# A change to a kernel

A Trainium2 kernel in raw Bass. Each change is traced through the code before it is run; then its result is given, and at the end why.

## The inputs

From the reference program:

~~~python
D_MODEL = 1024
BATCH = 1
SEQ = 512
DEPTH = 1
N_MEM = 256
RMS_EPS = 1e-6
GN_EPS = 1e-5
ATT_HEADS = 8
ATT_HEAD_DIM = 64
ATT_WIDTH = ATT_HEADS * ATT_HEAD_DIM
ROT_DIM = ATT_HEAD_DIM // 4
ROPE_THETA = 500000.0
DILATED_PATTERNS = ((128, 1), (512, 4), (2048, 16))
RET_HEADS = 4
RET_HEAD_DIM = 128
RET_WIDTH = RET_HEADS * RET_HEAD_DIM
RET_CHUNK = 128
RET_ROPE_THETA = 10000.0
MIX_WIDTH = ATT_WIDTH + RET_WIDTH
IN_PROJ_WIDTH = 3 * ATT_WIDTH + 4 * RET_WIDTH
XATT_HEADS = 4
XATT_HEAD_DIM = D_MODEL // XATT_HEADS
FFN_HIDDEN = -(-(8 * D_MODEL) // (3 * 256)) * 256
DEPTH_2 = 2
HEAD_DIM = 64
LRU_WIDTH = D_MODEL // 2
LRU_BLOCKS = LRU_WIDTH // HEAD_DIM
SB_HEADS = D_MODEL // 256
FOX_HEADS = D_MODEL // 256
SB_WIDTH = SB_HEADS * HEAD_DIM
FOX_WIDTH = FOX_HEADS * HEAD_DIM
D_MIX = LRU_WIDTH + SB_WIDTH + FOX_WIDTH
CONV_WIDTH = 4
LRU_C = 8.0
D_FF = 2816
Q_BLOCK = 128
N_SUB = 3
EPS = 1e-6
N_IN = sum(SPLIT_SIZES)
_drawn_inputs = setup_inputs
def setup_inputs(seed=0):
    out = dict(first_inputs(seed))
    for name, value in second_inputs(seed + 1).items():
        if name != "x":
            out[name + "_2"] = value
    return out
def setup_inputs(seed=0):
    import zlib
    import numpy as np
    out = dict(_drawn_inputs(seed))
    spreads = {}
    factors = {'b_ada_2': 2.966,
     'b_fgate_2': 47.184,
     'conv_b_2': 5.288,
     'b_rgate_2': 63.413,
     'b_igate_2': 24.999,
     'g_qk_2': 5.613}
    for name, (base, spread) in spreads.items():
        noise = np.random.default_rng([zlib.crc32(name.encode()), seed]).standard_normal(out[name].shape)
        drawn = base * np.exp(spread * noise) if base else spread * noise
        out[name] = __import__('jax').numpy.asarray(drawn.astype(out[name].dtype))
    for name, factor in factors.items():
        out[name] = (out[name] * factor).astype(out[name].dtype)
    return out
~~~

## The kernel

This version passes the check below. Parts that the changes do not touch are left out, as marked.

~~~python
from collections import deque
from contextlib import ExitStack
import numpy as np
import concourse.bass as bass
from concourse import mybir
F32 = mybir.dt.float32
F32R = mybir.dt.float32r
ALU = mybir.AluOpType
ACT = mybir.ActivationFunctionType
AX = mybir.AxisListType
D = 1024
S = 512
KT = 8
TT = 4
NMEM = 256
FF = 2816
HALF = 11
# ... lines 18 to 20 left out
C_ID, C_TRI, C_NT, C_NONE, C_SADD, C_CADD, C_SMUL, C_PA, C_PR, C_SEL, C_ONE = (
    0, 128, 640, 768, 896, 1024, 1152, 1280, 1408, 1536, 1538)
CB_W = 1540
# ... lines 24 to 50 left out
    for at, dim, theta, width in ((0, 16, 500000.0, 64), (2, 128, 10000.0, 128)):
# ... lines 52 to 69 left out
def op_transpose(e, *a, **k):
# ... lines 71 to 73 left out
def op_tensor_tensor(e, *a, **k):
    return e.tensor_tensor(*a, **k)
def op_tensor_scalar(e, *a, **k):
    return e.tensor_scalar(*a, **k)
def op_scalar_tensor_tensor(e, *a, **k):
    return e.scalar_tensor_tensor(*a, **k)
def op_tensor_tensor_scan(e, *a, **k):
    return e.tensor_tensor_scan(*a, **k)
def op_tensor_tensor_reduce(e, *a, **k):
    return e.tensor_tensor_reduce(*a, **k)
def op_tensor_reduce(e, *a, **k):
    return e.tensor_reduce(*a, **k)
def op_tensor_copy(e, *a, **k):
    return e.tensor_copy(*a, **k)
def op_reciprocal(e, *a, **k):
# ... lines 89 to 94 stand in the diff
    def __init__(self):
        self.todo = {e: [] for e in ("sp", "pe", "act", "dve", "pool")}
        self.count = {}
        self.clock = dict.fromkeys(("sp", "pe", "act", "dve", "pool", "dma"), 0.0)
        self.done = {}
    @staticmethod
# ... lines 101 to 106 stand in the diff
            return max(n, 64) * (4 if args[1].dtype == F32 else 1) / 2400
        if op is op_transpose:
            return 0.06
        if engine == "act":
            return 0.19 + n / 1200
        if op is op_reciprocal:
            n *= 6
        elif op is op_tensor_tensor_scan:
            n *= 2
        return 0.07 + n / 960
    def put(self, engine, op, after, sem, by, args, kw):
        flat = []
        stack = list(after)
        while stack:
# ... lines 121 to 123 left out
            elif t is not None:
                flat.append(t)
        if sem is not None:
            self.count[sem] = self.count.get(sem, 0) + by
        self.todo[engine].append((op, args, kw, flat, sem, by))
        unit = "dma" if op is op_dma_start else engine
        start = max([self.clock[unit]] + [self.done.get(t, 0.0) + 0.1 for t in flat])
        self.clock[unit] = start + self.price(engine, op, args, kw)
        if sem is not None:
            self.done[(sem, self.count[sem])] = self.clock[unit] + (2.0 if unit == "dma" else 0.0)
        return (sem, self.count[sem]) if sem is not None else None
    def pe(self, op, after, *args, mark=False, **kw):
# ... lines 136 to 141 stand in the diff
        return self.put("pool", op, after, "pool", 1, args, kw)
    def dma(self, sem, op, after, *args, engine="sp", **kw):
        return self.put(engine, op, after, sem, 16, args, kw)
    def when(self, need):
        if need is None:
            return 0.0
        if isinstance(need, list):
            return max([0.0] + [self.when(x) for x in need])
        return self.done.get(need, 0.0) + 0.1
    def last(self, *engines):
        return [(e, self.count[e]) for e in engines if self.count.get(e)]
    def run(self, name, engine, sems):
        seen = {}
        for op, args, kw, after, sem, by in self.todo[name]:
            need = {}
            for s, v in after:
                need[s] = max(need.get(s, 0), v)
            for s in sorted(need):
                if seen.get(s, 0) < need[s]:
                    engine.wait_ge(sems[s], need[s])
                    seen[s] = need[s]
            ins = op(engine, *args, **kw)
            if sem is not None:
                ins.then_inc(sems[sem], by)
def build(nc, I, out):
    Q = Queues()
    base = (nc.sbuf_base + 127) // 128 * 128
    TB = 2048
    def at(name, off_bytes, shape, dt=F32):
        return nc.alloc_sbuf_tensor_at(name, shape, dt, offset=base + off_bytes)
    X = at("X", 0, [128, KT, S])
    HH = at("HH", 8 * TB, [128, KT, S], F32R)
    HL = at("HL", 16 * TB, [128, KT, S], F32R)
    NS, NW, SLAB = 3, 3, 2048
    WS = at("WS", 24 * TB, [128, NS, SLAB])
    WH = at("WH", 36 * TB, [128, NW, SLAB], F32R)
    WL = at("WL", 48 * TB, [128, NW, SLAB], F32R)
# ... lines 179 to 184 left out
    CB = const("CB", [128, CB_W])
    ACC = const("ACC", [128, 512])
    PC = const("PC", [128, 340])
# ... lines 188 to 190 left out
    NSM = 6
    SD = const("SD", [128, NSM, 16])
    RC = const("RC", [128, NSM, 16])
    CC = const("CC", [128, 8])
    CS = const("CS", [128, 8])
    EPS = const("EPS", [128, 4])
    SM = const("SM", [128, 4, 4])
    LAM = const("LAM", [128, 4, 4])
    FG = const("FG", [128, 6, 16])
    BF = const("BF", [128, 4])
    R0 = 66
    def region(name, t, shape, dt=F32):
        n = 4 * int(np.prod(shape[1:]))
        assert (R0 + t) * TB + n <= 103 * TB
        return at(name, int((R0 + t) * TB), shape, dt)
    SQ = region("SQ", 33, [128, 2, S])
    TM = region("TM", 35, [128, 2, S])
# ... lines 208 to 220 left out
    MH = region("MH", 0, [128, KT, NMEM], F32R)
    ML = region("ML", 4, [128, KT, NMEM], F32R)
# ... lines 223 to 229 left out
    GH = region("GH", 0, [128, HALF, S], F32R)
    GL = region("GL", 11, [128, HALF, S], F32R)
    Y1 = region("Y1", 22, [128, KT, S])
    SG = region("SG", 30, [128, 2, S])
    FXQ = region("FXQ", 0, [128, 2, S])
    FXK = region("FXK", 2, [128, 2, S])
    FXV = region("FXV", 4, [128, TT, 256])
    SBQ = region("SBQ", 6, [128, 2, S])
    SBK = region("SBK", 8, [128, 2, S])
    SBV = region("SBV", 10, [128, TT, 256])
    LA = region("LA", 12, [128, 4, S])
# ... lines 241 to 255 stand in the diff
    ring = deque([0, 1, 2, 3])
    held = set()
    def take(hold=False):
        b = next(x for x in ring if x not in held)
        ring.remove(b)
        ring.append(b)
        if hold:
            held.add(b)
        return b
    def let_go(b, tok):
        free[b] = tok
        held.discard(b)
    ident = CB[:, C_ID:C_ID + 128]
    def f(ap):
        return ap.bitcast(F32)
    def mm(out_, l, r, start, stop, *after, mark=False, skip=False):
        return Q.pe(op_matmul, (*after,), out_, l, r, start=start, stop=stop, skip_group_check=skip, mark=mark)
# ... lines 273 to 279 left out
    class Task:
# ... lines 281 to 284 left out
        def step(self):
            try:
                self.need = next(self.gen)
                self.steps += 1
            except StopIteration:
                self.over = True
    class Window:
        def __init__(self, gens, width, gate=None):
# ... lines 293 to 304 left out
        def step(self):
            best = min(self.options(), key=lambda x: x[0])
            t = best[1]
            if t is None:
                t = Task(self.rest.popleft())
                self.live.append(t)
                self.begun += 1
            t.step()
            if t.over:
                self.live.remove(t)
            self.over = not self.rest and not self.live
    chains = {}
    def chain(name, work):
        chains.setdefault(name, deque()).append(work if isinstance(work, Window) else Task(work))
    def best():
        for c in chains.values():
            while c and c[0].over:
                c.popleft()
        live = [(c[0].at(), n) for n, c in chains.items() if c]
        return min(live) if live else (None, None)
    def pump(most=3):
        for _ in range(most):
# ... lines 327 to 333 left out
    def drain(*names):
        while True:
            at_, name = best()
            if name is None or (names and not any(chains.get(n) for n in names)):
                return
            assert at_ < BLOCKED
            chains[name][0].step()
    def run(gen):
        for _ in gen:
            pump()
    items = []
    def w_cols(w, c0, n, kt=KT):
        v = w.rearrange("(k p) c -> p k c", p=128)
        items.append(("w", v[:, 0:kt, c0:c0 + n], (kt, n)))
# ... lines 348 to 361 left out
    def plan():
        w_in = I["w_in"][0]
        for c in range(14):
            w_cols(w_in, c * 256, 256)
        for c in range(4):
            w_cols(I["w_out"][0], c * 256, 256)
        for c in range(8):
            w_cols(I["w_kv_mem"][0], c * 256, 256)
        for c in range(4):
            w_cols(I["w_q_mem"][0], c * 256, 256)
        for c in range(4):
            w_cols(I["w_o_mem"][0], c * 256, 256)
        plan_ffn(I["w_gate_up"][0], I["w_down"][0])
# ... lines 375 to 382 stand in the diff
            plan_ffn(I["w_ffn_up_2"][l, 1], I["w_ffn_down_2"][l, 1])
    plan()
    weights = items
    items = []
    ada = []
    for l in range(2):
        v = I["w_ada_2"][l].rearrange("(p k) n -> p k n", k=8)
        for n in range(18):
            for kh in range(2):
                ada.append(("ada", v[:, 4 * kh:4 * kh + 4, n * 512:(n + 1) * 512], (l, n, kh)))
# ... lines 393 to 407 left out
    def emit_dma():
# ... lines 409 to 412 left out
        kind, src, dims = order[i]
# ... lines 414 to 440 left out
        yield [x[2] for x in pend]
        flush_ada()
    def emit_use():
        i = pos["use"]
        pos["use"] += 1
        kind, src, dims = order[i]
# ... lines 447 to 462 left out
        else:
# ... lines 464 to 467 left out
            hi = Q.act(op_activation, (ws_in[s], wh_free[h],), WH[:, h, 0:n], WS[:, s, 0:n], ACT.Copy)
            lo = Q.dve(op_tensor_tensor, (ws_in[s], hi, wh_free[h],), WL[:, h, 0:n], WS[:, s, 0:n], f(WH[:, h, 0:n]), ALU.subtract)
# ... lines 470 to 475 left out
    def next_slab():
# ... lines 477 to 482 left out
        kind, _, dims = weights[i]
        h = i % NW
        n = int(np.prod(dims))
        if kind == "w2":
            vh = WH[:, h, 0:n].rearrange("p (k t c) -> p k t c", k=dims[0], t=2)
            vl = WL[:, h, 0:n].rearrange("p (k t c) -> p k t c", k=dims[0], t=2)
        else:
            vh = WH[:, h, 0:n].rearrange("p (k c) -> p k c", k=dims[0])
            vl = WL[:, h, 0:n].rearrange("p (k c) -> p k c", k=dims[0])
        return i, vh, vl, ready[i]
    def done_slab(i, tok):
        wh_free[i % NW] = tok
    def mm3_w(out_, wh, wl, xh, xl, start, stop, *after, mark=False, skip=False):
        mm(out_, wh, xh, start, False, *after, skip=skip)
        mm(out_, wh, xl, False, False, skip=skip)
        return mm(out_, wl, xh, False, stop, mark=mark, skip=skip)
    def mm3_x(out_, xh, xl, wh, wl, start, stop, *after, mark=False):
# ... lines 500 to 512 stand in the diff
            if last:
                let_go(banks[m], evac(m0 + m, PB[banks[m]][:, 0:ntok], t))
                done_slab(i, t)
            if c % unit == unit - 1:
                yield
    def proj_tm(ntok, xh, xl, xt, evac):
        i, vh, vl, wt = next_slab()
        for b2 in range(ntok // 2):
            b = take(True)
            for u in range(2):
                j = 2 * b2 + u
                for k in range(KT):
                    t = mm3_x(PB[b][:, u * 256:(u + 1) * 256], xh[:, k, j * 128:(j + 1) * 128],
                              xl[:, k, j * 128:(j + 1) * 128], vh[:, k, :], vl[:, k, :],
                              k == 0, k == KT - 1, wt, xt[k], free[b] if k == 0 and u == 0 else None,
                              mark=(k == KT - 1))
# ... lines 529 to 532 left out
    small = [0]
    def stat(tile, b, sel, ng, first, tok, col=0, ntok=TT, last=True):
        for j in range(ntok):
            t = mm(PB[b][:, col + j * ng:col + (j + 1) * ng], tile[:, j * 128:(j + 1) * 128], sel,
                   first and j == 0, last and j == ntok - 1, tok, cb_in,
                   free[b] if first and j == 0 else None, mark=(j == ntok - 1), skip=True)
        return t
    def root(b, n, scale, eps, tok):
        s = small[0] % NSM
        small[0] += 1
        a = Q.act(op_activation, (tok, eps_tok, Q.last("dve"),), SD[:, s, 0:n], PB[b][:, 0:n], ACT.Sqrt, bias=EPS[:, eps:eps + 1],
                                         scale=scale)
        free[b] = a
        r = Q.dve(op_reciprocal, (a, Q.last("pe"),), RC[:, s, 0:n], SD[:, s, 0:n])
        return s, r
    def spread(b, s, ng, tok, ntok=TT):
        w = 128 // ng
        for j in range(ntok):
            for g in range(ng):
                c = j * ng + g
                t = mm(PB[b][g * w:(g + 1) * w, j * 128:(j + 1) * 128], RC[:, s, c:c + 1].to_broadcast([128, w]),
                       ident, True, True, tok, free[b] if j == 0 else None,
                       mark=(j == ntok - 1 and g == ng - 1))
        return t
    one = CB[:, C_ONE:C_ONE + 1]
    x_tok = [None] * KT
    sq_free = [None, None]
    h_tok = [None] * KT
    sqn = [0]
    def square(src, tok):
        i = sqn[0] % 2
        sqn[0] += 1
        t = Q.act(op_activation, (tok, sq_free[i],), SQ[:, i, :], src, ACT.Square)
        return i, t
# ... lines 567 to 575 left out
        sq_free[i] = u
# ... lines 577 to 594 left out
    def rms_h(tok, a_col, s_col, par, sb=6, rb=5):
        s, r = root(sb, TT, 1.0 / D, 0, tok)
        yield r
        rt = spread(rb, s, 1, r)
        yield from make_h(a_col, s_col, rb, rt, par)
    def split_into(k, src, tok):
        hi = Q.act(op_activation, (tok,), HH[:, k, :], src, ACT.Copy)
        lo = Q.dve(op_tensor_tensor, (tok, hi,), HL[:, k, :], src, f(HH[:, k, :]), ALU.subtract)
        h_tok[k] = [hi, lo]
# ... lines 604 to 623 left out
    P2 = {}
# ... lines 625 to 644 left out
    for _ in range(NS):
# ... lines 646 to 648 left out
    eps_tok = Q.dve(op_memset, (), EPS[:, 2:3], 1.0)
# ... lines 650 to 659 left out
        st = add_stat(i, t, 6, m == 0, m == KT - 1)
    widths = [(0, 0, 64), (1, 64, 66), (2, 130, 66), (3, 196, 72), (4, 268, 72)]
    b = 4
    for tl, c0, w in widths:
        t = Q.pe(op_transpose, (pr_tok, z_tok, cb_in, free[4],), PB[4][:, 0:128], PR[:, tl, :], ident, mark=True)
        pc_tok = free[4] = Q.dve(op_tensor_copy, (t,), PC[:, c0:c0 + w], PB[4][:, 0:w])
    cs_tok = Q.act(op_activation, (cc_in,), CS[:, :], CC[:, :], ACT.Silu)
    def col(c):
        return PC[:, c:c + 1]
# ... lines 669 to 671 left out
    drain()
    rp = {}
# ... lines 674 to 701 left out
    def tm_out(dst, c, key):
        def evac(b2, ps, t):
            tk = Q.act(op_activation, (t,), dst[:, 2 * b2:2 * b2 + 2, c * 256:(c + 1) * 256], ps, ACT.Copy)
            rp[key, c, b2] = tk
            return tk
        return evac
    for c in range(2):
        run(proj_tm(TT, HH, HL, h_tok, tm_out(AV, c, "av")))
    pump(3)
    sm_free = [None] * 4
    def soft_attention(items, score, n_of, ss, pt, finish, ptb, shift=0):
        ssf = [None] * len(ss)
        ptf = [None] * len(pt)
        over = set()
# ... lines 716 to 728 stand in the diff
        return [item(it, h, i) for it, (h, i) in enumerate(items)]
    def norm_rows(sstile, sm, n, tok):
        r = Q.dve(op_reciprocal, (tok,), sm[:, 3:4], sm[:, 2:3])
        return Q.dve(op_tensor_scalar, (tok, r,), sstile[:, 0:n], sstile[:, 0:n], sm[:, 3:4], None, ALU.mult)
    def dil_score(h, i, sb, sst, sm, f1):
        n = 128 * (i + 1)
        po, m = 64 * (h % 2), h // 2
        t = mm(PB[sb][:, 0:n], AQ[po:po + 64, m, i * 128:(i + 1) * 128], AK[po:po + 64, m, 0:n], True, True,
               rp["aq", m], rp["ak", m], free[sb], mark=True)
        a = Q.dve(op_tensor_tensor_reduce, (t, msk_in, f1), out=sst[:, 0:n], in0=PB[sb][:, 0:n], in1=MSK[:, 512 - n:512], scale=0.125, scalar=-3e38,
            op0=ALU.add, op1=ALU.max, accum_out=sm[:, 0:1])
        free[sb] = a
        g = Q.dve(op_tensor_scalar, (a,), sm[:, 1:2], sm[:, 0:1], -1.0, None, ALU.mult)
        x = Q.act(op_activation, (g,), sst[:, 0:n], sst[:, 0:n], ACT.Exp, bias=sm[:, 1:2],
                                         accum_out=sm[:, 2:3])
        return norm_rows(sst, sm, n, x)
    an = {}
    def att_norm(m, src, gain, key, dst=None):
        i, t = square(src[:, m, :], an[key, m])
        yield t
        u = stat(SQ[:, i, :], 6, CB[:, C_SEL:C_SEL + 2], 2, True, t)
        sq_free[i] = u
        s, r = root(6, 2 * TT, 1.0 / 64, 0, u)
        yield r
        rt = spread(6, s, 2, r)
        an[key, m] = free[6] = Q.dve(op_scalar_tensor_tensor, (rt, t, pc_tok, Q.last("dve"),), out=src[:, m, :], in0=src[:, m, :], scalar=gain, in1=PB[6][:, :], op0=ALU.mult, op1=ALU.mult)
        yield
    def head_pair_finish(v, vkeys, dst, key):
        def finish(h, i, ptt, tok, blocks):
            po, m = 64 * (h % 2), h // 2
            for j in range(blocks):
                t = mm(PB[7][po:po + 64, i * 128:(i + 1) * 128], v[:, j, h * 64:(h + 1) * 64],
                       ptt[:, j * 128:(j + 1) * 128], j == 0, j == blocks - 1, tok,
                       [rp[k] for k in vkeys(h)], free[7] if h % 2 == 0 and i == TT - 1 else None,
                       mark=(j == blocks - 1))
            if h % 2 == 1 and i == 0:
                an[key, m] = free[7] = Q.act(op_activation, (t,), dst[:, m, :], PB[7][:, :], ACT.Copy)
            return t
        return finish
# ... lines 768 to 778 left out
    drain("rope")
# ... lines 780 to 791 left out
        ssf = [None, None]
# ... lines 793 to 815 left out
        free[6] = c
        yield c
        rt = spread(6, s, 1, c)
# ... lines 819 to 822 left out
        sq_free[i] = u
        s, r = root(6, TT, 1.0 / 128, 1, u)
        yield r
        rt = spread(6, s, 1, r)
# ... lines 827 to 839 left out
        run(proj_fm(2, HH, HL, h_tok, rg_out, False, m0=2 * c))
# ... lines 841 to 843 left out
    drain()
# ... lines 845 to 857 left out
        rt = spread(5, s, 1, r)
        last = None
# ... lines 860 to 884 left out
        sq_free[0] = sq_free[1] = t
# ... lines 886 to 908 left out
    drain()
# ... lines 910 to 920 left out
        run(proj_fm(2, MH, ML, mem_tok, km_out, False, ntok=NMEM, m0=2 * c))
    for c in range(4):
        run(proj_tm(2, MH, ML, mem_tok, vm_out(c)))
    drain()
# ... lines 925 to 936 left out
        free[sb] = x
# ... lines 938 to 956 left out
    drain()
# ... lines 958 to 966 left out
    drain()
    chain("s", post(Y, "post_mem_g", gcol("pre_ffn_g"), None, pc_tok, sqs))
    drain()
# ... lines 970 to 1039 left out
    drain()
    flush_ada()
    def mod_cols(l):
        g0 = P2["g_norm", l]
# ... lines 1044 to 1054 left out
    def s2(l, j):
# ... lines 1056 to 1058 left out
    def x_add(j, toks):
        def evac(m, ps, t, whole=True):
            x_tok[m] = Q.dve(op_scalar_tensor_tensor, (t, x_tok[m]), out=X[:, m, :], in0=ps, scalar=g2(j)(m),
                             in1=X[:, m, :], op0=ALU.mult, op1=ALU.add)
            if whole:
                toks.append(x_tok[m])
            return x_tok[m]
        return evac
    def ffn2(j, want):
        sqs, xt = [], []
        ev = x_add(j, xt)
        if want:
            chain("w", watch(lambda m: X[:, m, :], xt, sqs, 4))
        run(ffn(lambda half, m, ps, t: ev(m, ps, t, whole=half == 1)))
        drain()
        return sqs
    mt = mod_cols(0)
    chain("s", post(Y1, "post_ffn_g", a2(0), s2(0, 0), mt, sqs))
    drain()
# ... lines 1078 to 1137 stand in the diff
            def evac(b2, ps, t):
# ... lines 1139 to 1171 stand in the diff
            lx[m] = Q.act(op_activation, (t, w_done,), LA[:, m, :], ps, ACT.Copy)
            return lx[m]
        def conv(m):
            t = Q.act(op_activation, (lx[m], w_done, pc_tok), LB[:, m, :], LA[:, m, :], ACT.Identity,
                      bias=col(cbias + m), scale=col(cw + 12 + m))
            for s_ in range(1, 4):
                t = Q.dve(op_scalar_tensor_tensor, (t,), out=LB[:, m, s_:S], in0=LA[:, m, 0:S - s_],
                          scalar=col(cw + (3 - s_) * 4 + m), in1=LB[:, m, s_:S], op0=ALU.mult, op1=ALU.add)
            lx["u", m] = t
        def lru():
# ... lines 1182 to 1187 stand in the diff
                    bk = take()
                    t = mm(PB[bk][:, :], BD[:, g, m, :], LB[:, m, :], True, True, bd_in, bz, lx["u", m],
                           free[bk], mark=True)
                    lx[g, m] = free[bk] = Q.act(op_activation, (t, w_done), dst[:, m, :], PB[bk][:, :], ACT.Sigmoid,
                                                bias=col(P2[bias, l] + m))
            gates.append(Q.last("pe"))
# ... lines 1194 to 1204 stand in the diff
                lx["m", m] = Q.dve(op_scalar_tensor_tensor, (a_, lx["t", m]), out=LA[:, m, :], in0=LA[:, m, :],
                                   scalar=1.0, in1=LC[:, m, :], op0=ALU.add, op1=ALU.mult)
                if m % 2:
                    yield None
            for m in range(4):
                lx["r", m] = Q.act(op_activation, (lx["m", m],), LA[:, m, :], LA[:, m, :], ACT.Sqrt)
            yield None
            for m in range(4):
# ... lines 1213 to 1218 stand in the diff
            st_free, w_free, sp_free = [None, None], [None, None], [None]
            spt = {}
# ... lines 1221 to 1237 stand in the diff
                                      CB[:, C_SMUL:C_SMUL + 128], ALU.mult)
                yield v
                mm(PB[bk][:, 0:128], ident, CB[:, C_SADD:C_SADD + 128], False, False, v, skip=True)
                t = mm(PB[bk][:, 0:n], CB[:, C_NT:C_NT + 128], SP[:, o:o + n], False, j == 3, v,
                       mark=(j == 3), skip=True)
                for j2 in range(j + 1, TT):
                    n2 = S - 128 * j2
# ... lines 1245 to 1314 stand in the diff
        if l:
            mt = mod_cols(1)
            chain("s", rms_h(sqs[-1], a2(0), s2(1, 0), mt))
            drain()
        sqs = ffn2(0, True)
        chain("s", rms_h(sqs[-1], a2(1), s2(l, 1), mt))
        drain()
        sqs = mixer2(l)
        chain("s", rms_h(sqs[-1], a2(2), s2(l, 2), mt))
        drain()
        sqs = ffn2(2, l == 0)
    for j in range(TT):
# ... lines 1327 to 1340 left out
    with ExitStack() as ctx:
        sems = {name: ctx.enter_context(nc.semaphore("s_" + name)) for name in Q.count}
        block = ctx.enter_context(nc.Block())
        @block.sync
        def _(e):
            Q.run("sp", e, sems)
            e.wait_ge(sems["out"], out_tok[1])
        @block.gpsimd
        def _(e):
            Q.run("pool", e, sems)
        @block.scalar
        def _(e):
            Q.run("act", e, sems)
        @block.vector
        def _(e):
            Q.run("dve", e, sems)
        @block.tensor
        def _(e):
            Q.run("pe", e, sems)
# ... lines 1360 to 1379 left out
~~~

## The check

Each version is built for the chip and then run in the instruction-level simulator with its race detector on. The run must end, and the outputs must be finite and agree with the reference within bounds. A version can fail by a data race, a semaphore race, a deadlock, NaN or inf, wrong values, a read of memory that it has not written, or a refusal by the build. The simulator fills memory that was never written with NaN and refuses most reads of bytes that still belong to an earlier tile.

## Change 1, to the kernel above

~~~diff
--- before.py
+++ after.py
@@ -89,6 +89,8 @@
     return e.reciprocal(*a, **k)
 def op_memset(e, *a, **k):
     return e.memset(*a, **k)
+def op_preload(e, name):
+    return e.preload_act_table_set(name)
 def op_dma_start(e, *a, **k):
     return e.dma_start(*a, **k)
 class Queues:
@@ -101,6 +103,8 @@
     def price(engine, op, args, kw):
         if op is op_dma_start:
             return int(np.prod(args[0].shape)) * 4 / 350e3
+        if op is op_preload:
+            return 1.3
         out = kw["out"] if "out" in kw else args[0]
         n = int(np.prod(out.shape[1:]))
         if op is op_matmul:
@@ -136,6 +140,8 @@
         return self.put("pe", op, after, "pe" if mark else None, 1, args, kw)
     def act(self, op, after, *args, **kw):
         return self.put("act", op, after, "act", 1, args, kw)
+    def table(self, name):
+        self.put("act", op_preload, (), None, 0, (name,), {})
     def dve(self, op, after, *args, **kw):
         return self.put("dve", op, after, "dve", 1, args, kw)
     def pool(self, op, after, *args, **kw):
@@ -241,15 +247,16 @@
     LB = region("LB", 16, [128, 4, S])
     LC = region("LC", 20, [128, 4, S])
     FB = region("FB", 24, [128, 4, S])
-    LD = region("LD", 24, [128, 4, S])
+    LD = region("LD", 6, [128, 4, S])
     BD = region("BD", 10, [128, 2, 4, 128])
     FS = region("FS", 28, [128, 2, S])
     FS2 = region("FS2", 32, [128, S])[:, :]
     FP = region("FP", 30, [128, 2, S])
-    SP = region("SP", 28, [128, 1408])
-    ST = region("ST", 2, [128, 2, S])
-    SW = region("SW", 4, [128, 2, S])
-    LG = region("LG", 12, [128, 4, S])
+    SP = region("SP", 12, [128, 1408])
+    ST = region("ST", 15, [128, 2, S])
+    SW = region("SW", 17, [128, 2, S])
+    LG = region("LG", 24, [128, 4, S])
+    FF4 = region("FF4", 28, [128, 4, S])
     OT = region("OT", 0, [128, TT, D])
     PB = [nc.alloc_psum_tensor(f"PB{i}", [128, 512], F32) for i in range(8)]
     free = {b: None for b in range(8)}
@@ -375,8 +382,10 @@
         for l in range(2):
             plan_ffn(I["w_ffn_up_2"][l, 0], I["w_ffn_down_2"][l, 0])
             w2 = I["w_in_2"][l]
+            w_cols(w2, 0, 256)
+            w_cols(w2, 256, 256)
             w_cols(w2, 2560, 4)
-            for c0 in (1792, 2048, 2304, 0, 256, 1024, 1280, 1536, 512, 768):
+            for c0 in (1792, 2048, 2304, 1024, 1280, 1536, 512, 768):
                 w_cols(w2, c0, 256)
             for c in range(4):
                 w_cols(I["w_out_2"][l], c * 256, 256)
@@ -500,13 +509,13 @@
         mm(out_, xh, wh, start, False, *after)
         mm(out_, xh, wl, False, False)
         return mm(out_, xl, wh, False, stop, mark=mark)
-    def proj_fm(ntile, xh, xl, xt, evac, kouter, ntok=S, m0=0, unit=2):
+    def proj_fm(ntile, xh, xl, xt, evac, kouter, ntok=S, m0=0, unit=2, ks=tuple(range(KT))):
         i, vh, vl, wt = next_slab()
         banks = [take(True) for _ in range(ntile)]
-        seq = [(k, m) for k in range(KT) for m in range(ntile)] if kouter else \
-              [(k, m) for m in range(ntile) for k in range(KT)]
+        seq = [(k, m) for k in ks for m in range(ntile)] if kouter else \
+              [(k, m) for m in range(ntile) for k in ks]
         for c, (k, m) in enumerate(seq):
-            first, last = k == 0, k == KT - 1
+            first, last = k == ks[0], k == ks[-1]
             t = mm3_w(PB[banks[m]][:, 0:ntok], vh[:, k, m * 128:(m + 1) * 128],
                       vl[:, k, m * 128:(m + 1) * 128], xh[:, k, 0:ntok], xl[:, k, 0:ntok], first, last,
                       wt, xt[k], free[banks[m]] if first else None, mark=last)
@@ -716,13 +725,14 @@
         def item(it, h, i):
             a, p, sm = it % len(ss), it % len(pt), it % 4
             n = n_of(i)
-            tok = score(h, i, 4 + it % 2 if ptb != 5 else 4, ss[a], SM[:, sm, :], ssf[a])
+            tok = score(h, i, 4 + it % 2 if ptb == 6 else 4, ss[a], SM[:, sm, :], ssf[a])
             yield [tok, lambda: it < len(pt) or it - len(pt) in over]
+            tb = take() if ptb is None else ptb
             for j in range(n // 128):
-                t = Q.pe(op_transpose, (tok, free[ptb] if j == 0 else None), PB[ptb][:, j * 128:(j + 1) * 128],
+                t = Q.pe(op_transpose, (tok, free[tb] if j == 0 else None), PB[tb][:, j * 128:(j + 1) * 128],
                          ss[a][:, j * 128:(j + 1) * 128], ident, mark=(j == n // 128 - 1))
             ssf[a] = t
-            c = free[ptb] = Q.act(op_activation, (t, ptf[p]), pt[p][:, 0:n], PB[ptb][:, 0:n], ACT.Copy)
+            c = free[tb] = Q.act(op_activation, (t, ptf[p]), pt[p][:, 0:n], PB[tb][:, 0:n], ACT.Copy)
             yield c
             ptf[p] = finish(h, i, pt[p], c, n // 128)
             over.add(it)
@@ -1078,60 +1088,62 @@
     def mixer2(l):
         hdone = []
         w_done = Q.last("pe", "act", "dve")
-        c8 = LAM[:, 3, :]
         lam = P2["lru_lambda_2", l]
-        t = Q.act(op_activation, (pc_tok, w_done,), LAM[:, 0, :], PC[:, lam:lam + 4], ACT.Abs)
-        t = Q.act(op_activation, (t,), LAM[:, 0, :], LAM[:, 0, :], ACT.Exp, scale=-1.0)
-        t = Q.act(op_activation, (t, eps_tok,), LAM[:, 0, :], LAM[:, 0, :], ACT.Ln, bias=EPS[:, 2:3])
-        u = Q.dve(op_tensor_scalar, (w_done,), LAM[:, 1, :], PC[:, lam:lam + 4], -1.0, 0.0, ALU.mult, ALU.max)
-        u = Q.dve(op_tensor_tensor, (t, u,), LAM[:, 2, :], LAM[:, 1, :], LAM[:, 0, :], ALU.add)
-        u = Q.dve(op_tensor_scalar, (u,), LAM[:, 3, :], LAM[:, 2, :], 8.0, None, ALU.mult)
-        c8t = Q.dve(op_tensor_scalar, (u,), LAM[:, 1, :], LAM[:, 3, :], -1.0, None, ALU.mult)
+        ring.remove(3)
+        lamt = []
+        def lam_consts():
+            t = Q.act(op_activation, (pc_tok, w_done,), LAM[:, 0, :], PC[:, lam:lam + 4], ACT.Abs)
+            t = Q.act(op_activation, (t,), LAM[:, 0, :], LAM[:, 0, :], ACT.Exp, scale=-1.0)
+            t = Q.act(op_activation, (t, eps_tok,), LAM[:, 0, :], LAM[:, 0, :], ACT.Ln, bias=EPS[:, 2:3])
+            u = Q.dve(op_tensor_scalar, (w_done,), LAM[:, 1, :], PC[:, lam:lam + 4], -1.0, 0.0, ALU.mult, ALU.max)
+            u = Q.dve(op_tensor_tensor, (t, u,), LAM[:, 2, :], LAM[:, 1, :], LAM[:, 0, :], ALU.add)
+            u = Q.dve(op_tensor_scalar, (u,), LAM[:, 3, :], LAM[:, 2, :], 8.0, None, ALU.mult)
+            lamt.append(Q.dve(op_tensor_scalar, (u,), LAM[:, 1, :], LAM[:, 3, :], -1.0, None, ALU.mult))
         bz = Q.pool(op_memset, (w_done,), BD[:, :, :, :], 0.0)
         for g, nm in ((0, "w_rgate_2"), (1, "w_igate_2")):
             v = I[nm][l].rearrange("(m u) i j -> u i m j", u=2)
             for u2 in range(2):
                 bd_in = Q.dma("bd", op_dma_start, (bz,), BD[64 * u2:64 * u2 + 64, g, :, 64 * u2:64 * u2 + 64], v[u2], engine="act")
-        bf_in = Q.dma("bf", op_dma_start, (w_done,), BF[:, :], I["b_fgate_2"][l:l + 1, :].to_broadcast([128, 4]), engine="act")
-        i, vh, vl, wt = next_slab()
-        b = take()
-        for j in range(TT):
+        bf_in = Q.dma("bf", op_dma_start, (w_done,), BF[0:4, 0:1], I["b_fgate_2"][l:l + 1, :].rearrange("o h -> h o"), engine="act")
+        fx = {}
+        def fgate_logits():
+            i, vh, vl, wt = next_slab()
+            b = take(True)
             for k in range(KT):
-                t = mm3_x(PB[b][:, 4 * j:4 * j + 4], HH[:, k, j * 128:(j + 1) * 128],
-                          HL[:, k, j * 128:(j + 1) * 128], vh[:, k, :], vl[:, k, :], k == 0, k == KT - 1,
-                          wt, h_tok[k], free[b] if j == 0 and k == 0 else None, mark=(k == KT - 1))
-        done_slab(i, t)
-        t = Q.dve(op_tensor_tensor, (t, bf_in, w_done,), FG[:, 0, :].rearrange("p (j h) -> p j h", h=4), PB[b][:, 0:16].rearrange("p (j h) -> p j h", h=4),
-            BF[:, :].unsqueeze(1).to_broadcast([128, 4, 4]), ALU.add)
-        free[b] = t
-        t1 = Q.act(op_activation, (t, w_done,), FG[:, 1, :], FG[:, 0, :], ACT.Abs)
-        t1 = Q.act(op_activation, (t1,), FG[:, 1, :], FG[:, 1, :], ACT.Exp, scale=-1.0)
-        t1 = Q.act(op_activation, (t1,), FG[:, 1, :], FG[:, 1, :], ACT.Ln, bias=EPS[:, 2:3])
-        t2 = Q.dve(op_tensor_scalar, (t,), FG[:, 2, :], FG[:, 0, :], 0.0, None, ALU.min)
-        lf = Q.dve(op_tensor_tensor, (t1, t2,), FG[:, 3, :], FG[:, 2, :], FG[:, 1, :], ALU.subtract)
-        nf = Q.dve(op_tensor_scalar, (lf,), FG[:, 4, :], FG[:, 3, :], -1.0, None, ALU.mult)
-        fx = {}
+                t = mm3_w(PB[b][0:4, :], vh[:, k, :], vl[:, k, :], HH[:, k, :], HL[:, k, :], k == 0, k == KT - 1,
+                          wt, h_tok[k], free[b] if k == 0 else None, mark=(k == KT - 1))
+                if k % 2:
+                    yield
+            done_slab(i, t)
+            g, e, lf, F_ = (FF4[0:4, n, :] for n in range(4))
+            t = Q.act(op_activation, (t, bf_in, w_done), g, PB[b][0:4, :], ACT.Identity, bias=BF[0:4, 0:1])
+            let_go(b, t)
+            u = Q.act(op_activation, (t,), e, g, ACT.Abs)
+            u = Q.act(op_activation, (u,), e, e, ACT.Exp, scale=-1.0)
+            u = Q.act(op_activation, (u,), e, e, ACT.Ln, bias=EPS[0:4, 2:3])
+            u = Q.dve(op_scalar_tensor_tensor, (u, t), out=lf, in0=g, scalar=0.0, in1=e, op0=ALU.min,
+                      op1=ALU.subtract)
+            fx["F"] = Q.dve(op_tensor_tensor_scan, (u,), F_, lf, lf, 0.0, ALU.add, ALU.min)
         def fgates():
-            yield [lf, nf]
-            for i_ in range(TT):
-                for jj in range(i_ + 1):
-                    l_ = CB[:, C_TRI:C_TRI + 128] if jj == i_ else CB[:, C_TRI + 128:C_TRI + 256]
-                    t = mm(PB[4][:, 4 * i_:4 * i_ + 4], l_, FG[:, 3, 4 * jj:4 * jj + 4], jj == 0, jj == i_,
-                           lf, free[4] if i_ == 0 else None, mark=(i_ == TT - 1 and jj == i_))
+            yield [lambda: "F" in fx]
+            yield fx["F"]
+            F_ = FF4[0:4, 3, :]
+            for j in range(TT):
+                t = Q.pe(op_transpose, (fx["F"], free[4] if j == 0 else None), PB[4][:, 4 * j:4 * j + 4],
+                         F_[:, j * 128:(j + 1) * 128], CB[0:4, C_ID:C_ID + 4], mark=(j == TT - 1))
             fx["q"] = free[4] = Q.act(op_activation, (t,), FG[:, 5, :], PB[4][:, 0:16], ACT.Copy)
             for h in range(4):
                 bk = 4 + (h + 1) % 2
-                for jj in range(TT):
-                    n = S - 128 * jj
-                    t = mm(PB[bk][:, jj * 128:S], FG[:, 4, 4 * jj + h:4 * jj + h + 1].to_broadcast([128, 128]),
-                           CB[:, C_TRI:C_TRI + n], jj == 0, jj == TT - 1, nf, free[bk] if jj == 0 else None,
-                           mark=(jj == TT - 1))
-                fx["k", h] = free[bk] = Q.act(op_activation, (t, w_done,), FB[:, h, :], PB[bk][:, :], ACT.Copy)
+                t = mm(PB[bk][:, :], CB[0:4, C_ID + h:C_ID + h + 1].to_broadcast([4, 128]), F_, True, True,
+                       fx["F"], free[bk], mark=True)
+                fx["k", h] = free[bk] = Q.act(op_activation, (t, w_done,), FB[:, h, :], PB[bk][:, :], ACT.Copy,
+                                              scale=-1.0)
                 yield None
+            fx["gates"] = t
         chain("s", fgates())
-        def fm_out(dst, key, scale=1.0):
+        def fm_out(dst, key, scale=1.0, more=()):
             def evac(m, ps, t):
-                an[key, m] = Q.act(op_activation, (t, w_done,), dst[:, m, :], ps, ACT.Copy, scale=scale)
+                an[key, m] = Q.act(op_activation, (t, w_done, list(more)), dst[:, m, :], ps, ACT.Copy, scale=scale)
                 return an[key, m]
             return evac
         def tm_out1(dst, key, *more):
@@ -1139,33 +1151,50 @@
                 rp[key, b2] = Q.act(op_activation, (t, w_done, list(more)), dst[:, 2 * b2:2 * b2 + 2, :], ps, ACT.Copy)
                 return rp[key, b2]
             return evac
-        run(proj_fm(2, HH, HL, h_tok, fm_out(FXQ, "fq"), False))
-        run(proj_fm(2, HH, HL, h_tok, fm_out(FXK, "fk"), False))
-        gq = P2["g_qk", l]
-        for m in range(2):
-            chain("s", att_norm(m, FXQ, col(gq), "fq"))
-            chain("s", att_norm(m, FXK, col(gq + 1), "fk"))
-        run(proj_tm(TT, HH, HL, h_tok, tm_out1(FXV, "fv")))
+        def fx_norm():
+            gq = P2["g_qk", l]
+            tiles = [(FXQ, "fq", 0, gq), (FXK, "fk", 0, gq + 1), (FXQ, "fq", 1, gq), (FXK, "fk", 1, gq + 1)]
+            for n, (src, key, m, _) in enumerate(tiles):
+                yield lambda key=key, m=m: (key, m) in an
+                i, t = square(src[:, m, :], an[key, m])
+                yield t
+                u = stat(SQ[:, i, :], 6, CB[:, C_SEL:C_SEL + 2], 2, n == 0, t, col=8 * n, last=n == 3)
+                sq_free[i] = u
+            yield lambda: ("r", 3) in lx
+            sd = FG[:, 0:2, :].rearrange("p a b -> p (a b)")
+            rc = FG[:, 2:4, :].rearrange("p a b -> p (a b)")
+            a_ = free[6] = Q.act(op_activation, (u, eps_tok, w_done), sd, PB[6][:, 0:32], ACT.Sqrt,
+                                 bias=EPS[:, 0:1], scale=1.0 / 64)
+            r = Q.dve(op_reciprocal, (a_,), rc, sd)
+            yield r
+            for n, (src, key, m, g) in enumerate(tiles):
+                bk = (6, 5)[n % 2]
+                for j in range(TT):
+                    for u2 in range(2):
+                        c = 8 * n + 2 * j + u2
+                        t = mm(PB[bk][u2 * 64:(u2 + 1) * 64, j * 128:(j + 1) * 128],
+                               FG[:, 2 + c // 16, c % 16:c % 16 + 1].to_broadcast([128, 64]), ident, True, True, r,
+                               free[bk] if j == 0 else None, mark=(j == TT - 1 and u2 == 1))
+                an[key, m] = free[bk] = Q.dve(op_scalar_tensor_tensor, (t, pc_tok, u), out=src[:, m, :],
+                                              in0=src[:, m, :], scalar=col(g), in1=PB[bk][:, :], op0=ALU.mult,
+                                              op1=ALU.mult)
+                an["n", key, m] = True
+                yield None
         def fox_score(h, i, sb, sst, sm, f1):
             n = 128 * (i + 1)
             po, m = 64 * (h % 2), h // 2
             mm(PB[sb][:, 0:n], FXQ[po:po + 64, m, i * 128:(i + 1) * 128], FXK[po:po + 64, m, 0:n], True, False,
                an["fq", m], an["fk", m], free[sb])
             t = mm(PB[sb][:, n - 128:n], ident, CB[:, C_CADD:C_CADD + 128], False, True, mark=True)
-            a = Q.dve(op_scalar_tensor_tensor, (t, fx["k", h], f1,), out=sst[:, 0:n], in0=PB[sb][:, 0:n], scalar=0.125, in1=FB[:, h, 0:n], op0=ALU.mult,
-                op1=ALU.add)
+            a = Q.dve(op_tensor_tensor_reduce, (t, fx["k", h], fx["gates"], f1), out=sst[:, 0:n], in0=PB[sb][:, 0:n],
+                      in1=FB[:, h, 0:n], scale=0.125, scalar=-3e38, op0=ALU.add, op1=ALU.max, accum_out=sm[:, 0:1])
             free[sb] = a
-            a = Q.dve(op_tensor_scalar, (a, fx["q"],), sst[:, 0:n], sst[:, 0:n], FG[:, 5, 4 * i + h:4 * i + h + 1], None,
-                                                ALU.add)
-            a = Q.dve(op_tensor_reduce, (a,), sm[:, 0:1], sst[:, 0:n], AX.X, ALU.max)
-            g = Q.dve(op_tensor_scalar, (a,), sm[:, 1:2], sm[:, 0:1], -1.0, None, ALU.mult)
+            fq = FG[:, 5, 4 * i + h:4 * i + h + 1]
+            g = Q.dve(op_tensor_tensor, (a, fx["q"]), sm[:, 3:4], sm[:, 0:1], fq, ALU.add)
+            g = Q.dve(op_tensor_tensor, (g,), sm[:, 1:2], fq, sm[:, 3:4], ALU.subtract)
             x = Q.act(op_activation, (g,), sst[:, 0:n], sst[:, 0:n], ACT.Exp, bias=sm[:, 1:2],
                                              accum_out=sm[:, 2:3])
             return norm_rows(sst, sm, n, x)
-        chain("s", Window(soft_attention(
-            [(h, i) for h in range(4) for i in (3, 2, 1, 0)], fox_score, lambda i: 128 * (i + 1),
-            [FS[:, 0, :], FS[:, 1, :], FS2], [FP[:, 0, :], FP[:, 1, :]],
-            head_pair_finish(FXV, lambda h: [("fv", 0), ("fv", 1)], FXQ, "fo"), 6), 3))
         cw, cbias = P2["conv_w", l], P2["conv_b_2", l]
         lx = {}
         def lx_out(m, ps, t):
@@ -1182,6 +1211,7 @@
             for m in range(4):
                 yield lambda m=m: m in lx
                 conv(m)
+                yield None
             for g, dst, bias in ((0, LC, "b_rgate_2"), (1, LA, "b_igate_2")):
                 yield lx["u", 3]
                 for m in range(4):
@@ -1194,11 +1224,10 @@
             for m in range(4):
                 lx["iu", m] = Q.dve(op_tensor_tensor, (lx[1, m], gates[0]), LB[:, m, :], LB[:, m, :], LA[:, m, :],
                                     ALU.mult)
-            yield lambda: bool(fox_done)
             for m in range(4):
-                lx["a", m] = Q.act(op_activation, (lx[0, m], fox_done[0], c8t), LD[:, m, :], LC[:, m, :], ACT.Exp,
+                lx["a", m] = Q.act(op_activation, (lx[0, m], w_done, lamt), LD[:, m, :], LC[:, m, :], ACT.Exp,
                                    scale=LAM[:, 1, m:m + 1])
-                lx["t", m] = Q.act(op_activation, (lx["a", m], c8t), LC[:, m, :], LC[:, m, :], ACT.Tanh,
+                lx["t", m] = Q.act(op_activation, (lx["a", m], lamt), LC[:, m, :], LC[:, m, :], ACT.Tanh,
                                    scale=LAM[:, 3, m:m + 1])
                 a_ = Q.dve(op_tensor_tensor, (lx["a", m], lx["iu", m]), LA[:, m, :], LD[:, m, :], LD[:, m, :],
                            ALU.mult)
@@ -1213,6 +1242,8 @@
                 t = Q.dve(op_tensor_tensor, (lx["r", m],), LB[:, m, :], LB[:, m, :], LA[:, m, :], ALU.mult)
                 lx["h", m] = Q.dve(op_tensor_tensor_scan, (t, lx["t", m]), LC[:, m, :], LD[:, m, :], LB[:, m, :],
                                    0.0, ALU.mult, ALU.add)
+                if m == 3:
+                    lru_done.append(lx["h", 3])
                 yield None
         def sb_items():
             offs = {3: 1152, 2: 896, 1: 512, 0: 0}
@@ -1221,17 +1252,17 @@
             def item(it, h, j):
                 po, m = 64 * (h % 2), h // 2
                 n = S - 128 * j
-                bk = 4 + it % 2
+                bk = (3, 5)[it % 2]
                 def off(j_):
                     return 1280 if j_ == 3 and h % 2 else offs[j_]
                 o = off(j)
                 t = mm(PB[bk][:, 0:n], SBK[po:po + 64, m, j * 128:(j + 1) * 128], SBQ[po:po + 64, m, j * 128:S],
                        True, True, an["sq", m], an["sk", m], free[bk], mark=True)
                 st = ST[:, it % 2, 0:n]
-                u = Q.act(op_activation, (t, st_free[it % 2], fox_done[0]), st, PB[bk][:, 0:n], ACT.Abs)
+                u = Q.act(op_activation, (t, st_free[it % 2], lru_done), st, PB[bk][:, 0:n], ACT.Abs)
                 u = Q.act(op_activation, (u,), st, st, ACT.Exp, scale=-1.0)
                 u = Q.act(op_activation, (u,), st, st, ACT.Ln, bias=EPS[:, 2:3])
-                v = Q.dve(op_scalar_tensor_tensor, (u, sp_free[0], fox_done[0]), out=SP[:, o:o + n],
+                v = Q.dve(op_scalar_tensor_tensor, (u, sp_free[0], lru_done), out=SP[:, o:o + n],
                           in0=PB[bk][:, 0:n], scalar=0.0, in1=st, op0=ALU.max, op1=ALU.add)
                 st_free[it % 2] = v
                 spt[h, j] = v = Q.dve(op_tensor_tensor, (v,), SP[:, o:o + 128], SP[:, o:o + 128],
@@ -1245,70 +1276,106 @@
                     o2 = off(j2)
                     t = mm(PB[bk][:, n - n2:n], CB[:, C_NONE:C_NONE + 128], SP[:, o2:o2 + n2], False, j2 == 3,
                            spt[h, j2], mark=(j2 == 3), skip=True)
-                w = free[bk] = Q.act(op_activation, (t, w_free[it % 2], fox_done[0]), SW[:, it % 2, 0:n],
+                w = free[bk] = Q.act(op_activation, (t, w_free[it % 2], lru_done), SW[:, it % 2, 0:n],
                                      PB[bk][:, 0:n], ACT.Exp)
                 if j == 0:
                     sp_free[0] = t
                 yield w
-                p = mm(PB[7][po:po + 64, j * 128:S], SBV[:, j, h * 64:(h + 1) * 64], SW[:, it % 2, 0:n], j == 3,
-                       j == 0, w, rp["sv", 0], rp["sv", 1], free[7] if h % 2 == 0 and j == 3 else None, mark=True,
+                p = mm(PB[6][po:po + 64, j * 128:S], SBV[:, j, h * 64:(h + 1) * 64], SW[:, it % 2, 0:n], j == 3,
+                       j == 0, w, rp["sv", 0], rp["sv", 1], free[6] if h % 2 == 0 and j == 3 else None, mark=True,
                        skip=True)
                 w_free[it % 2] = p
                 if h % 2 and j == 0:
-                    an["so", m] = free[7] = Q.act(op_activation, (p,), SBQ[:, m, :], PB[7][:, :], ACT.Copy)
+                    an["so", m] = free[6] = Q.act(op_activation, (p,), SBQ[:, m, :], PB[6][:, :], ACT.Copy)
             return [item(4 * h + 3 - j, h, j) for h in range(4) for j in (3, 2, 1, 0)]
-        def width_norm(src, n, gain, key, k0):
-            for m in range(n):
-                i_, t = square(src[:, m, :], an[key, m])
-                yield t
-                u = stat(SQ[:, i_, :], 6, one, 1, m == 0, t, last=m == n - 1)
-                sq_free[i_] = u
-            s_, r = root(6, TT, 1.0 / (128 * n), 0, u)
-            yield r
-            rt = spread(6, s_, 1, r)
-            for m in range(n):
-                i_ = m % 2
-                t = Q.dve(op_scalar_tensor_tensor, (rt, an[key, m], pc_tok,), out=TM[:, i_, :], in0=src[:, m, :], scalar=gain(m), in1=PB[6][:, :], op0=ALU.mult,
-                    op1=ALU.mult)
-                hi = Q.act(op_activation, (t, hdone,), HH[:, k0 + m, :], TM[:, i_, :], ACT.Copy)
-                lo = Q.dve(op_tensor_tensor, (hi, t, hdone,), HL[:, k0 + m, :], TM[:, i_, :], f(HH[:, k0 + m, :]), ALU.subtract)
-                h_tok[k0 + m] = [hi, lo]
-                yield None
-            free[6] = t
-        gates, fox_done = [], []
+        gates, lru_done = [], []
+        def lg_out(m, ps, t):
+            lx["g", m] = Q.act(op_activation, (t, fox_done), LG[:, m, :], ps, ACT.Copy)
+            return lx["g", m]
+        def tail():
+            gm = P2["g_mix", l]
+            parts = [(LC, 4, 0, 0, "ly"), (FXQ, 2, 6, 6, "fo"), (SBQ, 2, 4, 4, "so")]
+            for m in range(4):
+                g = Q.act(op_activation, (lx["g", m],), LG[:, m, :], LG[:, m, :], ACT.Gelu_apprx_tanh)
+                an["ly", m] = Q.dve(op_tensor_tensor, (lx["h", m], g), LC[:, m, :], LC[:, m, :], LG[:, m, :],
+                                    ALU.mult)
+            for n, (src, width, _, _, key) in enumerate(parts):
+                for m in range(width):
+                    i_, t = square(src[:, m, :], an[key, m])
+                    u = stat(SQ[:, i_, :], 6, one, 1, n == 0 and m == 0, t, col=4 * n, last=n == 2 and m == 1)
+                    sq_free[i_] = u
+            s = small[0] % NSM
+            small[0] += 1
+            for c0, c1, width in ((0, 4, 4), (4, 12, 2)):
+                a_ = Q.act(op_activation, (u, eps_tok, Q.last("dve")), SD[:, s, c0:c1], PB[6][:, c0:c1], ACT.Sqrt,
+                           bias=EPS[:, 0:1], scale=1.0 / (128 * width))
+            free[6] = a_
+            r = Q.dve(op_reciprocal, (a_, Q.last("pe")), RC[:, s, 0:12], SD[:, s, 0:12])
+            spr = []
+            for n in range(3):
+                bk = (7, 5, 4)[n]
+                for j in range(TT):
+                    t = mm(PB[bk][:, j * 128:(j + 1) * 128],
+                           RC[:, s, 4 * n + j:4 * n + j + 1].to_broadcast([128, 128]), ident, True, True, r,
+                           free[bk] if j == 0 else None, mark=(j == TT - 1))
+                spr.append((bk, t))
+            c = 0
+            for (src, width, g0, k0, key), (bk, rt) in zip(parts, spr):
+                for m in range(width):
+                    i_ = c % 2
+                    c += 1
+                    t = Q.dve(op_scalar_tensor_tensor, (rt, an[key, m], pc_tok, Q.last("act") if c == 1 else None),
+                              out=TM[:, i_, :],
+                              in0=src[:, m, :], scalar=col(gm + g0 + m), in1=PB[bk][:, :], op0=ALU.mult, op1=ALU.mult)
+                    hi = Q.act(op_activation, (t, hdone,), HH[:, k0 + m, :], TM[:, i_, :], ACT.Copy)
+                    lo = Q.dve(op_tensor_tensor, (hi, t, hdone,), HL[:, k0 + m, :], TM[:, i_, :],
+                               f(HH[:, k0 + m, :]), ALU.subtract)
+                    h_tok[k0 + m] = [hi, lo]
+                free[bk] = t
+            yield None
+        chain("l", lru())
+        run(proj_fm(2, HH, HL, h_tok, lx_out, True))
+        run(proj_fm(2, HH, HL, h_tok, lx_out, False, m0=2))
+        Q.table("natural_log_exp_and_others")
+        lam_consts()
+        run(fgate_logits())
+        chain("s", fx_norm())
+        run(proj_fm(2, HH, HL, h_tok, fm_out(FXQ, "fq"), False))
+        run(proj_fm(2, HH, HL, h_tok, fm_out(FXK, "fk"), False))
+        run(proj_tm(TT, HH, HL, h_tok, tm_out1(FXV, "fv")))
+        while not lru_done:
+            chains["l"][0].step()
+        while ("n", "fk", 1) not in an:
+            chains["s"][0].step()
+            best()
+        Q.table("natural_log_exp_and_others")
+        fox_done = []
         def fox_end():
             fox_done.append(Q.last("pe", "act", "dve"))
             yield None
+        chain("s", Window(soft_attention(
+            [(h, i) for h in range(4) for i in (3, 2, 1, 0)], fox_score, lambda i: 128 * (i + 1),
+            [FS[:, 0, :], FS[:, 1, :], FS2], [FP[:, 0, :], FP[:, 1, :]],
+            head_pair_finish(FXV, lambda h: [("fv", 0), ("fv", 1)], FXQ, "fo"), None), 3))
         chain("s", fox_end())
-        chain("l", lru())
-        for c in range(2):
-            run(proj_fm(2, HH, HL, h_tok, lx_out, False, m0=2 * c))
-        run(proj_fm(2, HH, HL, h_tok, fm_out(SBQ, "sq", 0.125), False))
-        run(proj_fm(2, HH, HL, h_tok, fm_out(SBK, "sk"), False))
-        while not gates:
-            chains["l"][0].step()
+        run(proj_fm(2, HH, HL, h_tok, fm_out(SBQ, "sq", 0.125, lru_done), False))
+        run(proj_fm(2, HH, HL, h_tok, fm_out(SBK, "sk", 1.0, lru_done), False))
         run(proj_tm(TT, HH, HL, h_tok, tm_out1(SBV, "sv", gates)))
-        drain("s")
-        chain("s", Window(sb_items(), 2))
-        drain("l")
-        def lg_out(m, ps, t):
-            lx["g", m] = Q.act(op_activation, (t, lx["r", 3], lx["h", 3]), LG[:, m, :], ps, ACT.Gelu_apprx_tanh)
-            an["ly", m] = Q.dve(op_tensor_tensor, (lx["h", m], lx["g", m]), LC[:, m, :], LC[:, m, :], LG[:, m, :],
-                                ALU.mult)
-            return lx["g", m]
+        chain("b", Window(sb_items(), 2))
+        while not fox_done:
+            chains["s"][0].step()
+            best()
         for c in range(2):
             run(proj_fm(2, HH, HL, h_tok, lg_out, False, m0=2 * c))
         hdone.extend(Q.last("pe"))
-        gm = P2["g_mix", l]
-        chain("s2", width_norm(LC, 4, lambda m: col(gm + m), "ly", 0))
-        chain("s2", width_norm(FXQ, 2, lambda m: col(gm + 6 + m), "fo", 6))
         drain()
-        chain("s", width_norm(SBQ, 2, lambda m: col(gm + 4 + m), "so", 4))
+        chain("s", tail())
         drain()
+        ring.append(3)
         sqs, xt = [], []
         chain("w", watch(lambda m: X[:, m, :], xt, sqs))
         for c in range(4):
-            run(proj_fm(2, HH, HL, h_tok, x_add(1, xt), c == 0, m0=2 * c))
+            run(proj_fm(2, HH, HL, h_tok, x_add(1, xt), c == 0, m0=2 * c, ks=(0, 1, 2, 3, 6, 7, 4, 5)))
         drain()
         return sqs
     for l in range(2):
~~~

### Trace

1. Hunks in order.
- `op_preload`, its price and `Q.table`: an ACT instruction with no semaphore.
- Regions: LD 24→6, SP 28→12, ST 2→15, SW 4→17, LG 12→24, new FF4 at 28 (four tiles).
- `plan`: w_in_2 columns 0 and 256 move first.
- `proj_fm`: k order `ks`.
- `soft_attention`: `ptb=None` takes a ring bank, and scores use bank 4 unless ptb is 6.
- `mixer2` head: bank 3 leaves the ring, `lam_consts` is deferred, BF is loaded as [4,1], `fgate_logits` and `fgates` are feature-major.
- `fx_norm` on banks 6 and 5.
- `fox_score` fused into `tensor_tensor_reduce`.
- `lru` drops the `fox_done` gate and appends `lru_done`.
- `sb_items` on banks 3, 5 and 6.
- `tail` replaces `width_norm`, with a new issue order.

2. Slab order. The plan is 0, 256, 2560, 1792, 2048, 2304, 1024, 1280, 1536, 512, 768. The users are lx twice, `fgate_logits`, FXQ, FXK, FXV, SBQ, SBK, SBV, lg twice. The two lists match one to one.

3. Region overlaps, in 2 KiB tiles.
- LD 6–10 overlaps SBQ and SBK. Their evacuations wait `lru_done`, appended before those `run` calls by `while not lru_done`. It holds `lx["h", 3]`, the last DVE scan reading LD.
- ACT reads of LC finish earlier, because each scan waits `lx["t", m]`.
- BD 10–12 lies under SBV, which waits `gates`.
- SP 12–14.75, ST 15–17 and SW 17–19 overlap LA and LB. Their first writers all carry `lru_done`.
- LG 24–28 lies on FB, and `lg_out` waits `fox_done`.
- FF4 28–32 lies on FS and FP. F_ is tile 31, which is FP[1]. The first FS write waits `fx["gates"]`, the ACT copy behind the last matmul reading F_, and `fx["k", h]` follows the scan. FP writes are ACT copies behind transposes of that FS.
- FF4 itself is first written with `w_done`.
These close on the tokens quoted.

4. Forget-gate logits. `vh[:, k, :]` is [128,4] and the output is `PB[b][0:4, :]`, so logits are [head, token], with bias `BF[0:4, 0:1]`. `lf = min(g,0) − e` is log-sigmoid and never positive. The scan computes min(lf + state, lf). The state is never positive, so this is the running sum F. The transposes give `PB[4][:, 4j+h]` = F[h, 128j+p], the layout that `FG[:, 5, 4*i+h]` reads. The selector matmul broadcasts row h of F_ to 128 partitions, and `scale=-1.0` stores FB = −F_k. That is the quantity the old code built from `nf` with the triangular matmul.

5. How does `scale` act in `tensor_tensor_reduce`? The passing `dil_score` has `in0=PB[sb]`, `in1=MSK`, `scale=0.125`, `op0=ALU.add`. The lines that fill MSK are left out, so this use does not by itself separate in0·scale + in1 from (in0 + in1)·scale. The printed operands give op0 the two tensors `in0` and `in1`, with `scale` a separate argument beside the reduce seed `scalar=-3e38`. Read that way, `scale` multiplies the result of op0. The Trainium skill does not say where the scale is applied.

6. The old line was `scalar_tensor_tensor` with `scalar=0.125, op0=ALU.mult, op1=ALU.add`. It gave 0.125·qk + FB, with the decay unscaled. The new line passes the same FB with `scale=0.125, op0=ALU.add`. Under step 5 it gives 0.125·qk − 0.125·F_k. Does anything compensate? The FB copy has `scale=-1.0`, not −8.0. `fm_out(FXQ, "fq")` has scale 1.0, and `fx_norm` multiplies only by the gain and the reciprocal root. The bias is `sm1 = fq − (max + fq)`, which is −max up to rounding, so F_q cancels per row and cannot restore the key term. For a mask that is large and negative, a factor of 1/8 changes nothing. For FB it does, wherever lf is not practically zero: F sums over up to 512 tokens. The attention weights would decay eight times too slowly. They stay finite, since the row maximum is subtracted and each diagonal entry is unmasked. This leads to wrong values in "fo", then in `HH[:, 6:8]` and X.

7. Bank 6 in `fx_norm`. `stat` sets start only for n=0, j=0, and writes columns 8n+2j, covering 0–31. The Trainium skill, page "PSUM — Partial Sum Buffer", states that a first matmul clears the bank's written bits and later matmuls onto clear bits overwrite, so disjoint columns are safe. `free[6] = a_` follows, and the spread waits `r`, which follows `a_`. `rc` column c maps to `FG[:, 2 + c // 16, c % 16]`: c=0 is FG[2,0], c=17 is FG[3,1], c=31 is FG[3,15]. FG[5] is untouched. Bank 5 waits `free[5]`, the ACT copy from `fgates` for h=2.

8. Could the chains block each other? `fx_norm` waits `("r", 3) in lx` on chain "s", while chain "l" advances independently and is forced by `while not lru_done`. `lamt` must be filled before the Exp lines. Those lines sit after `yield lx["u", 3]` for g=1, and `lam_consts()` is called right after the second lx projection. Tile 3 is evacuated only at that projection's last step, leaving one `pump`. It does three steps at most, against conv(3) and two gate groups, so the Exp lines come on a later step. The body of `pump` is partly left out.

9. Ring banks. With three banks, two are held by `proj_fm`, and `take()` returns the third for `tb`. It is issued without a yield between the transposes and the copy that sets `free[tb]`. Fox scores all use bank 4, and each waits `free[sb]`, set before the yield. The sb items use 3, 5 and 6, fox finish uses 7, so the fox and sb chains share no bank. `PB[6]` starts after `free[6]`, the DVE op from `fx_norm` at n=2.

10. `tail`. Stats land in columns 0–11, with widths 512 and 256 scaled to match. Gains are gm+0, gm+6 and gm+4, as before. SD and RC hold 16 columns. The spreads wait `free[7]`, `free[5]` and `free[4]`. TM[0] rewritten at c=3 follows `lo` of c=1 on DVE, and that `lo` waited `hi`. The old `width_norm` relied on that chain too, and the semaphore wait on `hi` is what orders ACT's read. `ks` changes only the accumulation order, with start at k=0 and stop at k=5.

11. Weighing. No race, deadlock or unwritten read was followed to a failure. `preload_act_table_set` and the four-partition operands are new to the builder, and their handling is not printed. The fault that holds on every schedule, under the reading of step 5, is the unscaled −F_k entering an instruction whose 0.125 covers the sum. The forecast is a run that ends with finite outputs outside the bounds. A pass is possible if `scale` touches `in0` alone.

Verdict before the run: it gives wrong values (chance of passing: 25 in 100).

### Result

The version read memory that it had not written, or went out of bounds.

~~~text
RuntimeError: Attempt to read data for sbuf tensor FXK_99 (id: 56) accessed memory that's potentially conflicting with
  - GH_94 (line 177, 
~~~

## Trying a fix

The message, cut after GH's `line 177,`, says a read of FXK_99 (id 56) met bytes still owned by GH_94. GH spans region tiles 0–11 and FXK 2–4; `ffn2(0, True)` likely fills GH before `mixer2`. `an = {}` is made once for both layers, whereas `lx` and `fx` are made per call. In layer 1 the new gate `(key, m) in an` finds layer 0's entries, so `fx_norm` can square FXK before this layer's `fm_out(FXK, "fk")` is emitted, waiting on an old token. FXQ shares the hazard, and `while ("n", "fk", 1) not in an` ends at once for the same reason. The repair must make membership mean this layer. Dropping both key families at the head of `mixer2` mends every gate and leaves readers unchanged.

~~~diff
--- before.py
+++ after.py
@@ -1091,4 +1091,8 @@
         lam = P2["lru_lambda_2", l]
         ring.remove(3)
+        for key in ("fq", "fk"):
+            for m in range(2):
+                an.pop((key, m), None)
+                an.pop(("n", key, m), None)
         lamt = []
         def lam_consts():
~~~

With the old keys gone, each square in layer 1 is emitted only after its own evacuation and carries that token, and the forcing loop runs until the second FXK tile is normalised. No storage or semaphore is added. The order in layer 1 becomes that of layer 0. What remains is the doubt of steps 5 and 6: if `scale` covers the whole sum in `fox_score`, wrong values may now show. Chance of passing: 57 in 100.

The patched version passed the check.

The pass bears out that removing the layer 0 keys cures the fault. It does not show which instruction was refused, and FXQ's keys were not dropped alone; the patched version was not run on a chip. That `ffn2` fills GH is a guess at left-out lines, marked likely. No part of the change is lost, and the order added is the one the gate meant. The doubt about `scale` brought no wrong values. The printed lines show no other gate on `an` to mend.

## Why change 1 failed

The rule: a presence gate orders work only if its key is new in this trip. A key left from an earlier trip opens the gate at once, and its old token is already met. The original chained `att_norm` after both projections, so its tokens were fresh although `an` was shared.

A chip would be harmed (not run). The Trainium skill, page "PSUM — Partial Sum Buffer", states that ScalarE's queue is strict FIFO, so the early Square would read the earlier bytes before the FXK copy.

The trace in hindsight. Steps 7 and 8 traced `fx_norm` for one layer only. Step 8 ("`fx_norm` waits `("r", 3) in lx`") never tested the first gate, `(key, m) in an`, on the second trip of `for l in range(2)`. The place of `an = {}`, outside `mixer2`, and `chain("s", fx_norm())` ahead of the projections were enough to show it. Step 11's statement that no unwritten read was followed to a failure comes from this gap.

Steps 5 and 6 rested the verdict on "`scale` multiplies the result of op0", unknown builder behaviour. The patched version keeps that `tensor_tensor_reduce` line and agrees with the reference within bounds in the simulator, so the wrong values that steps 6 and 11 forecast from it did not appear; on a chip, not run.

Step 3 calls `fx["gates"]` "the ACT copy". It is `t`, the last matmul reading F_, and the ordering still holds.

To carry over. When a change gates deferred work on a key being present in a token dict, check where the dict is created and run the second trip of the enclosing loop. A key left from the earlier layer opens the gate and supplies a token that is already met.
